# A change to a kernel

A Trainium2 kernel in raw Bass. Each change is traced through the code before it is run; then its result is given, and at the end why.

## The inputs

From the reference program:

~~~python
D_MODEL = 1024
BATCH = 1
SEQ = 512
DEPTH = 1
ATT_GROUPS = ((128, 1), (512, 4), (2048, 16))
ATT_HEADS_PER_GROUP = 4
ATT_HEADS = ATT_HEADS_PER_GROUP * len(ATT_GROUPS)
ATT_HEAD_DIM = 128
ATT_BLOCK = 128
ATT_W = ATT_HEADS * ATT_HEAD_DIM
ATT_OUT_W = ATT_HEADS_PER_GROUP * ATT_HEAD_DIM
RET_HEADS = 4
RET_QK_DIM = D_MODEL // RET_HEADS
RET_V_DIM = 2 * D_MODEL // RET_HEADS
RET_QK_W = RET_HEADS * RET_QK_DIM
RET_V_W = RET_HEADS * RET_V_DIM
RET_CHUNK = 128
D_FF = 4 * D_MODEL
IN_SPLITS = (ATT_W, ATT_W, ATT_W, RET_QK_W, RET_QK_W, RET_V_W, RET_V_W, D_MODEL, D_MODEL)
IN_W = sum(IN_SPLITS)
EPS = 1e-6
DEPTH_2 = 2
N_A_LAYERS = DEPTH_2 // 2
N_B_LAYERS = DEPTH_2 - N_A_LAYERS
EXPAND = 2
CONV_D = EXPAND * D_MODEL
CONV_WIDTH = 3
N_HEADS = 16
HEAD_DIM = D_MODEL // N_HEADS
N_KV_GROUPS = 4
HEADS_PER_GROUP = N_HEADS // N_KV_GROUPS
ATTN_D = N_HEADS * HEAD_DIM
KV_D = N_KV_GROUPS * HEAD_DIM
N_BRANCH = 3
N_KV_STREAMS = 6
ROT_DIM = HEAD_DIM // 4
N_LOCAL = 2
def setup_inputs(seed=0):
    out = dict(first_inputs(seed))
    for name, value in second_inputs(seed + 1).items():
        if name != "x":
            out[name + "_2"] = value
    return out
def setup_inputs(seed=0):
    import zlib
    import numpy as np
    out = dict(_drawn_inputs(seed))
    spreads = {}
    factors = {'norm1_g': 2.975,
     'q_norm_g': 8.0,
     'k_norm_g': 8.0,
     'ret_gn_g': 7.076,
     'ret_gn_b': 7.146,
     'norm2_g': 2.84,
     'a_norm_2': 21.392,
     'kv_norm_2': 64.0,
     'cmp_pos_k_2': 64.0,
     'cmp_w1_k_2': 27.696,
     'cmp_w2_k_2': 28.568,
     'cmp_pos_v_2': 124.109,
     'b_norm_2': 64.0,
     'final_norm_2': 162.093,
     'w_kv_2': 3.305,
     'cmp_w1_v_2': 8.0,
     'cmp_w2_v_2': 6.757,
     'b_w_in_2': 3.22,
     'b_w_out_2': 3.173}
    for name, (base, spread) in spreads.items():
        noise = np.random.default_rng([zlib.crc32(name.encode()), seed]).standard_normal(out[name].shape)
        drawn = base * np.exp(spread * noise) if base else spread * noise
        out[name] = jnp.asarray(drawn.astype(out[name].dtype))
    for name, factor in factors.items():
        out[name] = (out[name] * factor).astype(out[name].dtype)
    return out
~~~

## The kernel

This version passes the check below. Parts that the changes do not touch are left out, as marked.

~~~python
from contextlib import ExitStack
import numpy as np
import concourse.bass as bass
from concourse import mybir
F32 = mybir.dt.float32
F32R = mybir.dt.float32r
BF16 = mybir.dt.bfloat16
ALU = mybir.AluOpType
ACT = mybir.ActivationFunctionType
AX = mybir.AxisListType.X
S = 512
D = 1024
# ... lines 13 to 113 left out
def lay_out():
# ... lines 115 to 118 left out
    def ret_qk(h):
        for part, off in (("rq", 4608), ("rk", 5632)):
# ... lines 121 to 123 left out
    def ret_v(h):
        rows(("rv", h), "w_in", 0, 6656 + h * 512, ("x", 0), "out_d")
    ret_qk(0)
    ret_v(0)
    for h in range(4):
# ... lines 129 to 139 left out
        for c in range(2):
            chunk(("pb", h, c), "w_proj_b", h * 512, 4, c * 512, 512)
            for j in range(4):
                col(("pb", h, c, j), ("pb", h, c), j * 128, 4, ("or", h), "out_d" if h else "out_a")
# ... lines 144 to 218 left out
    SLOT.append(_halves[0] if _c[0] in HALF else _next // 2)
# ... lines 220 to 263 left out
def squared(s, k):
    return [("square", s, k)] + ([("sum_split", s)] if k == 7 else [])
# ... lines 266 to 270 left out
def rooted(s, key, after):
# ... lines 272 to 274 left out
    at = ROOT[s]
    return o[:n] + flat(t[:at]) + [("sum_squares", s), ("root", s)] + o[n:] + flat(t[at:])
# ... lines 277 to 300 left out
def ret_qk_steps(h):
    return flat([steps((part, h, j)) for part in ("rq", "rk") for j in range(2)])
def sevens(s, groups):
    out, later = [], {}
    for i, (f, g, n) in enumerate(products(groups)):
# ... lines 306 to 311 stand in the diff
        c = PIECE_OF.get(n)
        if c:
            out.append(("cv_sum" if f in CONV else "piece_sum", f, g, c))
        out += after_chunk(("seven", f, g, n))
        if (f, g, n) == ("z", 3, 2):
# ... lines 317 to 335 left out
def make_order():
    o = [("warm", i) for i in range(WARM[0])]
    for b in range(2):
        o += [("warm", i) for i in range(WARM[0], WARM[1])] if b else []
        o += [("x_norm", b)] + [(what, b, j) for what in ("turn_x", "x_gain", "x_in", "x_low") for j in range(2)]
    o += [("warm", i) for i in range(WARM[1], WARM[2])]
    for k in range(4):
        o += [("w_part", k)] + [("mm", ("q", 0, b), k) for b in range(2)]
    o += [("x_norm", b) for b in (2, 3)]
    o += [(what, 2, j) for j in range(4) for what in ("turn_x", "x_in", "x_low")]
# ... lines 346 to 348 left out
    for g in range(3):
        for part in "qk":
            at = len(main) if main[16:] else 0
            main += row_steps(part, g)[0 if main[16:] else 16:]
            extra += [(at + ATT["norm", part, g, b], ("norm_qk", part, g, b)) for b in range(4)]
# ... lines 354 to 361 left out
    extra.append((at + ATT["log"], ("mix_log",), ("mix_zero",)))
    extra.append((at + ATT["pick"], ("mix_pick",), ("mix_sum",), *[("mix_parts", g) for g in range(3)]))
    for h in range(4):
        extra.append((at + ATT["mix", h], *[("mix", h, g) for g in range(3)], ("mix_add", h)))
    extra += [(ATT["turned", k], ("x_turn", k)) for k in range(8)]
    main += ret_qk_steps(0) + row_steps("rv", 0) + flat([steps(("rg", 0, 0, j)) for j in range(2)])
    o += placed(main, extra)
    o.append(("end", "att"))
    for h in range(4):
        main = flat([steps(("rg", h, c, j)) for c in range(0 if h else 1, 2) for j in range(2)])
        extra = [(RET["decay", h, kb], ("decay", h, kb)) for kb in range(4)] + [(RET["next", h], ("next_decay", h))]
        extra += [(RET["parts", h, kb], ("decay_parts", h, kb)) for kb in range(4)]
# ... lines 374 to 378 left out
        extra += [(RET["gated", h, jj], ("gated_ret", h, jj), ("gated_mul", h, jj), ("gated_low", h, jj)) for jj in range(4)]
        main += flat([steps(("pb", h, c, j)) for c in range(2) for j in range(4)])
        if h < 3:
            main += row_steps("rv", h + 1)
        o += placed(main, extra)
    o.append(("end", "ret"))
    o += [("x_again",)] + [("split_oa", h) for h in range(4)]
# ... lines 386 to 394 left out
    o.append(("end", "mix"))
# ... lines 396 to 411 left out
    o += [("norm", 4, k) for k in range(9)]
# ... lines 413 to 508 left out
ATT = {("norm", "q", 0, 0): 30, ("turn", "q", 0, 0): 51, ("norm", "q", 0, 1): 33, ("turn", "q", 0, 1): 54,
       ("norm", "q", 0, 2): 40, ("turn", "q", 0, 2): 56, ("norm", "q", 0, 3): 42, ("turn", "q", 0, 3): 59,
       ("norm", "k", 0, 0): 19, ("turn", "k", 0, 0): 37, ("norm", "k", 0, 1): 30, ("turn", "k", 0, 1): 40,
       ("norm", "k", 0, 2): 34, ("turn", "k", 0, 2): 41, ("norm", "k", 0, 3): 35, ("turn", "k", 0, 3): 59,
# ... lines 513 to 515 left out
       ("norm", "q", 1, 0): 19, ("turn", "q", 1, 0): 39, ("norm", "q", 1, 1): 23, ("turn", "q", 1, 1): 46,
       ("norm", "q", 1, 2): 28, ("turn", "q", 1, 2): 54, ("norm", "q", 1, 3): 31, ("turn", "q", 1, 3): 63,
       ("norm", "k", 1, 0): 24, ("turn", "k", 1, 0): 39, ("norm", "k", 1, 1): 32, ("turn", "k", 1, 1): 42,
       ("norm", "k", 1, 2): 36, ("turn", "k", 1, 2): 43, ("norm", "k", 1, 3): 37, ("turn", "k", 1, 3): 49,
# ... lines 520 to 522 left out
       ("norm", "q", 2, 0): 26, ("turn", "q", 2, 0): 45, ("norm", "q", 2, 1): 26, ("turn", "q", 2, 1): 49,
       ("norm", "q", 2, 2): 29, ("turn", "q", 2, 2): 51, ("norm", "q", 2, 3): 38, ("turn", "q", 2, 3): 54,
       ("norm", "k", 2, 0): 26, ("turn", "k", 2, 0): 41, ("norm", "k", 2, 1): 28, ("turn", "k", 2, 1): 41,
       ("norm", "k", 2, 2): 32, ("turn", "k", 2, 2): 41, ("norm", "k", 2, 3): 34, ("turn", "k", 2, 3): 45,
# ... lines 527 to 529 left out
       "lse": 63, "pick": 68, ("mix", 0): 86, ("mix", 1): 100, ("mix", 2): 103, ("mix", 3): 108,
# ... lines 531 to 547 left out
ROOT = {1: 3, 2: 3, 3: 0}
# ... lines 549 to 578 left out
STRETCHES['', 'att'] = {
    "tensor": {
# ... lines 581 to 601 left out
        319: [('mix_pick',)], 326: [('probs', 10, 0)], 339: [('values', 8)], 341: [('mix', 0, 1)],
        342: [('mix', 3, 1)], 346: [('mix', 3, 2), ('mix', 0, 2)], 349: [('mix', 1, 1)],
        352: [('mix', 2, 1), ('mix', 0, 0)], 353: [('mix', 1, 2)], 355: [('mix', 3, 0)], 359: [('mix', 2, 0)],
        363: [('mix', 1, 0)], 365: [('values', 10)], 368: [('mix', 2, 2)],
    },
    "scalar": [
        ('x_norm', 0), ('x_norm', 1), ('w_part', 0), ('x_in', 0, 0), ('w_part', 1), ('w_part', 2),
        ('x_in', 1, 0), ('x_norm', 2), ('x_norm', 3), ('w_part', 3), ('x_in', 2, 0),
        ('w_piece', ('q', 0, 1), 0), ('x_in', 2, 1), ('x_in', 0, 1), ('x_turn', 2), ('x_turn', 1),
        ('w_piece', ('q', 0, 1), 1), ('w_piece', ('q', 0, 1), 2), ('x_in', 1, 1), ('w_piece', ('q', 0, 1), 3),
        ('w', 2), ('x_in', 2, 2), ('x_in', 2, 3), ('q', 0, 1), ('q', 0, 0), ('norm_qk', 'q', 0, 1),
        ('norm_qk', 'q', 0, 0), ('q', 0, 2), ('q', 0, 3), ('norm_qk', 'q', 0, 2), ('w', 3), ('x_turn', 0),
        ('norm_qk', 'q', 0, 3), ('x_turn', 5), ('turn_qk', 'q', 0, 2), ('k', 0, 1), ('k', 0, 0), ('w', 4),
        ('x_turn', 6), ('turn_qk', 'q', 0, 0), ('norm_qk', 'k', 0, 0), ('k', 0, 2), ('norm_qk', 'k', 0, 2),
        ('k', 0, 3), ('norm_qk', 'k', 0, 1), ('w', 5), ('norm_qk', 'k', 0, 3), ('turn_qk', 'k', 0, 0),
        ('w', 6), ('v', 0, 1), ('v', 0, 0), ('x_turn', 4), ('exps', 0), ('x_turn', 3), ('w', 7), ('v', 0, 2),
        ('x_turn', 7), ('normed', 0), ('turn_qk', 'k', 0, 2), ('exps', 1), ('normed', 1), ('w', 8),
        ('q', 1, 0), ('probs', 0, 1), ('q', 1, 1), ('v', 0, 3), ('q', 1, 2), ('norm_qk', 'q', 1, 0),
        ('norm_qk', 'q', 1, 2), ('w', 9), ('norm_qk', 'q', 1, 1), ('probs', 1, 0), ('probs', 0, 0),
        ('q', 1, 3), ('norm_qk', 'q', 1, 3), ('probs', 1, 1), ('turn_qk', 'q', 1, 2), ('exps', 2), ('w', 10),
        ('values', 1), ('k', 1, 0), ('values', 0), ('k', 1, 1), ('norm_qk', 'k', 1, 1), ('k', 1, 2),
        ('norm_qk', 'k', 1, 0), ('norm_qk', 'k', 1, 2), ('w', 11), ('k', 1, 3), ('exps', 3), ('normed', 2),
        ('norm_qk', 'k', 1, 3), ('turn_qk', 'q', 1, 0), ('probs', 2, 1), ('normed', 3), ('v', 1, 1), ('w', 12),
        ('v', 1, 0), ('turn_qk', 'k', 1, 0), ('w', 13), ('v', 1, 2), ('probs', 3, 0), ('probs', 2, 0),
        ('probs', 3, 1), ('w', 14), ('exps', 5), ('v', 1, 3), ('exps', 4), ('q', 2, 0), ('normed', 5),
        ('turn_qk', 'k', 1, 2), ('values', 3), ('probs', 5, 0), ('q', 2, 1), ('norm_qk', 'q', 2, 0),
        ('q', 2, 2), ('q', 2, 3), ('w', 15), ('values', 2), ('norm_qk', 'q', 2, 2), ('norm_qk', 'q', 2, 1),
        ('norm_qk', 'q', 2, 3), ('normed', 4), ('probs', 4, 0), ('exps', 7), ('k', 2, 0), ('w', 16),
        ('k', 2, 1), ('turn_qk', 'q', 2, 0), ('norm_qk', 'k', 2, 1), ('k', 2, 2), ('k', 2, 3),
        ('norm_qk', 'k', 2, 0), ('turn_qk', 'q', 2, 2), ('w', 17), ('norm_qk', 'k', 2, 2),
        ('norm_qk', 'k', 2, 3), ('values', 5), ('values', 4), ('exps', 6), ('turn_qk', 'k', 2, 2),
        ('normed', 7), ('normed', 6), ('w', 18), ('turn_qk', 'k', 2, 0), ('probs', 6, 0), ('exps', 8),
        ('normed', 8), ('probs', 7, 0), ('v', 2, 1), ('v', 2, 0), ('exps', 9), ('normed', 9), ('v', 2, 2),
        ('w', 19), ('v', 2, 3), ('exps', 11), ('probs', 9, 0), ('values', 6), ('rq', 0, 0), ('values', 7),
        ('normed', 11), ('probs', 8, 0), ('w', 20), ('exps', 10), ('normed', 10), ('rk', 0, 0), ('values', 9),
        ('mix_log',), ('probs', 11, 0), ('rq', 0, 1), ('values', 11), ('w', 21), ('mix_pick',), ('w', 22),
        ('probs', 10, 0), ('values', 8), ('rv', 0, 0), ('rk', 0, 1), ('rv', 0, 3), ('rv', 0, 1), ('rv', 0, 2),
        ('w', 23), ('rg', 0, 0, 0), ('values', 10), ('w', 24), ('rg', 0, 0, 1),
    ],
    "vector": [
        ('x_norm', 0), ('x_gain', 0, 0), ('x_norm', 1), ('x_low', 0, 0), ('x_gain', 1, 0), ('w_part', 0),
        ('x_low', 1, 0), ('w_part', 1), ('w_part', 2), ('x_norm', 2), ('x_norm', 3), ('w_part', 3),
        ('x_gain', 0, 1), ('x_low', 2, 0), ('w_piece', ('q', 0, 1), 0), ('x_low', 2, 1), ('x_gain', 1, 1),
        ('x_low', 0, 1), ('w_piece', ('q', 0, 1), 1), ('w_piece', ('q', 0, 1), 2), ('x_low', 1, 1),
        ('w_piece', ('q', 0, 1), 3), ('x_low', 2, 2), ('w', 2), ('x_low', 2, 3), ('x_turn', 1), ('x_turn', 2),
        ('x_turn', 3), ('q', 0, 0), ('q', 0, 1), ('norm_qk', 'q', 0, 1), ('norm_qk', 'q', 0, 0), ('q', 0, 2),
        ('norm_qk', 'q', 0, 2), ('q', 0, 3), ('norm_qk', 'q', 0, 3), ('w', 3), ('k', 0, 0), ('w', 4),
        ('x_turn', 7), ('k', 0, 1), ('x_turn', 5), ('k', 0, 2), ('norm_qk', 'k', 0, 0), ('norm_qk', 'k', 0, 1),
        ('turn_qk', 'q', 0, 1), ('k', 0, 3), ('norm_qk', 'k', 0, 2), ('x_turn', 0), ('norm_qk', 'k', 0, 3),
        ('w', 5), ('turn_qk', 'q', 0, 3), ('turn_qk', 'k', 0, 1), ('w', 6), ('scores', 0, 0),
        ('turn_qk', 'k', 0, 3), ('x_turn', 6), ('scores', 0, 1), ('normed', 0), ('scores', 1, 0),
        ('x_turn', 4), ('scores', 1, 1), ('w', 7), ('normed', 1), ('w', 8), ('q', 1, 0), ('q', 1, 2),
        ('scores', 2, 0), ('q', 1, 1), ('norm_qk', 'q', 1, 0), ('norm_qk', 'q', 1, 1), ('q', 1, 3),
        ('norm_qk', 'q', 1, 3), ('w', 9), ('norm_qk', 'q', 1, 2), ('scores', 3, 0), ('scores', 2, 1),
        ('turn_qk', 'q', 1, 1), ('scores', 3, 1), ('w', 10), ('k', 1, 1), ('k', 1, 0), ('normed', 2),
        ('norm_qk', 'k', 1, 1), ('k', 1, 2), ('norm_qk', 'k', 1, 0), ('w', 11), ('norm_qk', 'k', 1, 2),
        ('k', 1, 3), ('turn_qk', 'q', 1, 3), ('normed', 3), ('norm_qk', 'k', 1, 3), ('w', 12), ('w', 13),
        ('scores', 4, 0), ('turn_qk', 'k', 1, 1), ('scores', 5, 0), ('normed', 4), ('normed', 5), ('q', 2, 0),
        ('w', 14), ('q', 2, 1), ('q', 2, 2), ('norm_qk', 'q', 2, 0), ('turn_qk', 'k', 1, 3), ('q', 2, 3),
        ('w', 15), ('norm_qk', 'q', 2, 1), ('norm_qk', 'q', 2, 2), ('norm_qk', 'q', 2, 3), ('scores', 7, 0),
        ('turn_qk', 'q', 2, 1), ('k', 2, 0), ('scores', 6, 0), ('normed', 7), ('k', 2, 1), ('w', 16),
        ('turn_qk', 'q', 2, 3), ('norm_qk', 'k', 2, 0), ('k', 2, 2), ('norm_qk', 'k', 2, 1), ('k', 2, 3),
        ('norm_qk', 'k', 2, 2), ('w', 17), ('norm_qk', 'k', 2, 3), ('normed', 6), ('turn_qk', 'k', 2, 1),
        ('turn_qk', 'k', 2, 3), ('scores', 8, 0), ('normed', 8), ('w', 18), ('scores', 9, 0), ('normed', 9),
        ('scores', 11, 0), ('normed', 11), ('w', 19), ('scores', 10, 0), ('rq', 0, 0), ('normed', 10),
        ('rk', 0, 0), ('w', 20), ('rq', 0, 1), ('mix_log',), ('mix_pick',), ('w', 21), ('mix_zero',),
        ('mix_sum',), ('mix_parts', 1), ('w', 22), ('mix', 0, 1), ('mix_parts', 2), ('rk', 0, 1),
        ('mix_parts', 0), ('mix', 3, 1), ('mix', 3, 2), ('rv', 0, 0), ('mix', 1, 1), ('mix', 0, 2),
        ('mix', 0, 0), ('mix', 2, 1), ('mix', 1, 2), ('rv', 0, 3), ('mix_add', 0), ('mix', 3, 0), ('rv', 0, 2),
        ('w', 23), ('rv', 0, 1), ('mix', 2, 0), ('mix', 1, 0), ('mix_add', 1), ('mix_add', 3), ('mix', 2, 2),
# ... lines 672 to 674 left out
STRETCHES['att', 'ret'] = {
    "tensor": {
        5: [('decay', 0, 1)], 10: [('decay', 0, 0)], 12: [('decay', 0, 3), ('decay', 0, 2)],
        18: [('ret', 0, 0)], 22: [('ret', 0, 2), ('ret', 0, 1), ('ret', 0, 3)], 31: [('gated_ret', 0, 2)],
        32: [('gated_ret', 0, 3)], 35: [('gated_ret', 0, 0)], 36: [('gated_ret', 0, 1)],
        72: [('decay', 1, 0), ('decay', 1, 3), ('decay', 1, 2)], 87: [('decay', 1, 1)], 118: [('ret', 1, 0)],
        120: [('ret', 1, 3)], 133: [('ret', 1, 2)], 138: [('ret', 1, 1)], 147: [('gated_ret', 1, 3)],
        148: [('gated_ret', 1, 2)], 151: [('gated_ret', 1, 0)], 168: [('gated_ret', 1, 1)],
        180: [('decay', 2, 0)], 219: [('decay', 2, 3), ('decay', 2, 2)], 227: [('decay', 2, 1)],
        249: [('ret', 2, 1), ('ret', 2, 0)], 255: [('ret', 2, 2)], 261: [('ret', 2, 3)],
        269: [('gated_ret', 2, 1)], 271: [('gated_ret', 2, 2)], 276: [('gated_ret', 2, 0)],
        287: [('gated_ret', 2, 3)], 316: [('decay', 3, 0)], 330: [('decay', 3, 1)],
        332: [('decay', 3, 3), ('decay', 3, 2)], 385: [('ret', 3, 1)], 390: [('ret', 3, 0)],
        397: [('ret', 3, 3)], 405: [('ret', 3, 2)], 420: [('gated_ret', 3, 1)], 421: [('gated_ret', 3, 2)],
        426: [('gated_ret', 3, 3)], 445: [('gated_ret', 3, 0)],
    },
    "scalar": [
        ('decay_parts', 0, 0), ('w', 25), ('decay_parts', 0, 2), ('decay_parts', 0, 3), ('rg', 0, 1, 1),
        ('decay_parts', 0, 1), ('ret', 0, 0), ('next_decay', 0), ('ret', 0, 2), ('ret', 0, 1), ('ret', 0, 3),
        ('rg', 0, 1, 0), ('gated_ret', 0, 2), ('w', 26), ('rq', 1, 0), ('gated_ret', 0, 3), ('rq', 1, 1),
        ('gated_ret', 0, 1), ('gated_ret', 0, 0), ('rk', 1, 0), ('pb', 0, 0, 0), ('w', 27), ('rk', 1, 1),
        ('w', 28), ('pb', 0, 1, 1), ('pb', 0, 0, 1), ('pb', 0, 0, 2), ('pb', 0, 0, 3), ('pb', 0, 1, 0),
        ('pb', 0, 1, 2), ('w', 29), ('decay_parts', 1, 0), ('pb', 0, 1, 3), ('decay_parts', 1, 2), ('w', 30),
        ('rv', 1, 2), ('decay_parts', 1, 1), ('rv', 1, 0), ('rv', 1, 1), ('rv', 1, 3), ('w', 31),
        ('ret', 1, 0), ('decay_parts', 1, 3), ('rg', 1, 0, 1), ('w', 32), ('ret', 1, 2), ('ret', 1, 1),
        ('ret', 1, 3), ('next_decay', 1), ('rg', 1, 1, 1), ('rg', 1, 0, 0), ('w', 33), ('rg', 1, 1, 0),
        ('rq', 2, 0), ('w', 34), ('gated_ret', 1, 2), ('gated_ret', 1, 0), ('rq', 2, 1), ('rk', 2, 0),
        ('gated_ret', 1, 1), ('gated_ret', 1, 3), ('rk', 2, 1), ('w', 35), ('w', 36), ('decay_parts', 2, 0),
        ('w', 37), ('rv', 2, 1), ('w', 38), ('rv', 2, 2), ('rv', 2, 0), ('decay_parts', 2, 3),
        ('decay_parts', 2, 1), ('rv', 2, 3), ('w', 39), ('decay_parts', 2, 2), ('ret', 2, 1), ('ret', 2, 0),
        ('rg', 2, 0, 1), ('ret', 2, 3), ('ret', 2, 2), ('w', 40), ('rg', 2, 0, 0), ('rg', 2, 1, 0), ('w', 41),
        ('rg', 2, 1, 1), ('w', 42), ('gated_ret', 2, 2), ('next_decay', 2), ('rq', 3, 1), ('gated_ret', 2, 0),
        ('gated_ret', 2, 3), ('gated_ret', 2, 1), ('rq', 3, 0), ('rk', 3, 1), ('rk', 3, 0), ('w', 43),
        ('w', 44), ('decay_parts', 3, 1), ('w', 45), ('w', 46), ('rv', 3, 2), ('decay_parts', 3, 0),
        ('rv', 3, 0), ('w', 47), ('rv', 3, 1), ('rv', 3, 3), ('decay_parts', 3, 2), ('ret', 3, 1), ('w', 48),
        ('decay_parts', 3, 3), ('w', 49), ('rg', 3, 1, 0), ('rg', 3, 1, 1), ('rg', 3, 0, 0), ('ret', 3, 2),
        ('rg', 3, 0, 1), ('ret', 3, 3), ('ret', 3, 0), ('ga', 0, 1), ('ga', 0, 0), ('w', 50), ('ga', 1, 1),
        ('w', 51), ('ga', 2, 0), ('ga', 1, 0), ('ga', 2, 1), ('gated_ret', 3, 2), ('w', 52),
        ('gated_ret', 3, 3), ('gated_ret', 3, 1), ('gated_ret', 3, 0), ('ga', 3, 1), ('w', 53), ('ga', 3, 0),
        ('w', 54), ('w', 55),
    ],
    "vector": [
        ('decay', 0, 1), ('decay', 0, 0), ('decay', 0, 3), ('decay', 0, 2), ('decay_parts', 0, 0),
        ('decay_parts', 0, 2), ('ret', 0, 0), ('decay_parts', 0, 1), ('decay_parts', 0, 3), ('ret_norm', 0, 0),
        ('ret', 0, 1), ('ret', 0, 2), ('ret_norm', 0, 1), ('ret_norm', 0, 2), ('ret', 0, 3),
        ('ret_norm', 0, 3), ('w', 25), ('gated_ret', 0, 2), ('gated_ret', 0, 3), ('gated_ret', 0, 0),
        ('gated_mul', 0, 2), ('gated_mul', 0, 3), ('gated_mul', 0, 0), ('gated_ret', 0, 1),
        ('gated_mul', 0, 1), ('w', 26), ('gated_low', 0, 0), ('gated_low', 0, 2), ('gated_low', 0, 1),
        ('rk', 1, 0), ('gated_low', 0, 3), ('rq', 1, 0), ('rq', 1, 1), ('w', 27), ('rk', 1, 1),
        ('decay', 1, 0), ('w', 28), ('decay', 1, 1), ('w', 29), ('decay', 1, 2), ('w', 30),
        ('decay_parts', 1, 1), ('decay', 1, 3), ('rv', 1, 2), ('rv', 1, 1), ('decay_parts', 1, 0),
        ('rv', 1, 3), ('decay_parts', 1, 2), ('rv', 1, 0), ('ret', 1, 0), ('decay_parts', 1, 3), ('w', 31),
        ('ret_norm', 1, 0), ('ret', 1, 2), ('w', 32), ('ret_norm', 1, 2), ('ret', 1, 3), ('ret', 1, 1),
        ('ret_norm', 1, 3), ('ret_norm', 1, 1), ('gated_ret', 1, 0), ('gated_ret', 1, 2), ('w', 33),
        ('gated_ret', 1, 3), ('gated_mul', 1, 2), ('gated_mul', 1, 0), ('w', 34), ('gated_low', 1, 2),
        ('gated_mul', 1, 3), ('gated_ret', 1, 1), ('rq', 2, 1), ('gated_mul', 1, 1), ('rk', 2, 0),
        ('gated_low', 1, 1), ('gated_low', 1, 0), ('rq', 2, 0), ('gated_low', 1, 3), ('rk', 2, 1),
        ('pb', 1, 0, 0), ('decay', 2, 0), ('w', 35), ('pb', 1, 0, 1), ('pb', 1, 1, 1), ('pb', 1, 0, 2),
        ('pb', 1, 0, 3), ('w', 36), ('pb', 1, 1, 3), ('pb', 1, 1, 0), ('pb', 1, 1, 2), ('w', 37),
        ('decay', 2, 1), ('decay', 2, 3), ('w', 38), ('rv', 2, 1), ('decay', 2, 2), ('decay_parts', 2, 0),
        ('rv', 2, 2), ('rv', 2, 0), ('decay_parts', 2, 1), ('rv', 2, 3), ('ret', 2, 1), ('w', 39),
        ('decay_parts', 2, 2), ('decay_parts', 2, 3), ('ret', 2, 0), ('ret_norm', 2, 1), ('ret', 2, 3),
        ('ret_norm', 2, 0), ('ret', 2, 2), ('ret_norm', 2, 3), ('ret_norm', 2, 2), ('w', 40),
        ('gated_ret', 2, 2), ('gated_ret', 2, 0), ('gated_mul', 2, 2), ('w', 41), ('gated_mul', 2, 0),
        ('gated_ret', 2, 1), ('gated_ret', 2, 3), ('gated_mul', 2, 1), ('w', 42), ('gated_mul', 2, 3),
        ('rq', 3, 0), ('gated_low', 2, 3), ('rq', 3, 1), ('gated_low', 2, 2), ('gated_low', 2, 1),
        ('gated_low', 2, 0), ('w', 43), ('rk', 3, 0), ('rk', 3, 1), ('pb', 2, 0, 2), ('pb', 2, 0, 0),
        ('pb', 2, 0, 1), ('w', 44), ('decay', 3, 0), ('pb', 2, 1, 2), ('pb', 2, 0, 3), ('pb', 2, 1, 1),
        ('decay', 3, 1), ('pb', 2, 1, 0), ('w', 45), ('w', 46), ('pb', 2, 1, 3), ('decay_parts', 3, 1),
        ('decay_parts', 3, 0), ('decay', 3, 3), ('w', 47), ('rv', 3, 0), ('rv', 3, 3), ('rv', 3, 1),
        ('decay', 3, 2), ('rv', 3, 2), ('ret', 3, 0), ('ret', 3, 1), ('ret_norm', 3, 1), ('decay_parts', 3, 2),
        ('decay_parts', 3, 3), ('w', 48), ('ret', 3, 3), ('w', 49), ('ret', 3, 2), ('ret_norm', 3, 0),
        ('ret_norm', 3, 2), ('ret_norm', 3, 3), ('gated_ret', 3, 1), ('w', 50), ('gated_ret', 3, 2), ('w', 51),
        ('gated_mul', 3, 2), ('gated_ret', 3, 3), ('gated_mul', 3, 3), ('gated_low', 3, 3),
# ... lines 749 to 961 left out
    def tell(self, name, *key, by=1):
        self.count[name] = self.count.get(name, 0) + by
        self.at[name, *key] = self.count[name]
        self.newest = name, self.count[name]
        return self.sem(name), by
    def told(self, name, *key):
        return self.sem(name), self.at[name, *key] if self.counted else 1
# ... lines 969 to 977 left out
    def wait_ge(self, sem, value):
        if self.passed.get(id(sem), 0) < value:
            self.passed[id(sem)] = value
            if self.e is not None:
                self.e.wait_ge(sem, value)
class Counted:
    def then_inc(self, sem, by):
        return self
# ... lines 986 to 997 left out
        before = self.held.get(b)
# ... lines 999 to 1003 left out
def program(nc, ctx, a, out):
    S_ = Signals(nc, ctx)
    tell, told, ended = S_.tell, S_.told, S_.ended
# ... lines 1007 to 1018 left out
    rs = sb("rs", [128, S])
# ... lines 1020 to 1146 left out
    cu, rs2, cv_out = xT[:, 0:4, :], xT[:, 4, :], tmp25
# ... lines 1148 to 1157 left out
    def cv_piece(t, c):
        N, T = (int(x) - 1 for x in c)
# ... lines 1160 to 1166 left out
    def cv_free(f, q, c):
        fresh = [("hold", 7), ("sum_square", 2, 7), ("x_sum", 2, 7)]
        if f == "c":
            return [cv_taps(q - 1, c)] if q else fresh
        if (f, c) in (("u", "11"), ("u", "21"), ("u", "22"), ("b", "11"), ("b", "21")):
            old = {("u", "11"): ("z", "22"), ("u", "21"): ("z", "21"), ("u", "22"): ("b", "22"), ("b", "11"): ("z", "12"),
                   ("b", "21"): ("b", "21")}[f, c]
            return [cv_done(old[0], q - 1, old[1])] if q else fresh
        old = {("b", "22"): ("z", "11"), ("z", "11"): ("u", "22"), ("z", "12"): ("b", "11"), ("z", "21"): ("u", "21"),
               ("z", "22"): ("u", "11")}[f, c]
        return [cv_done(old[0], q, old[1])]
# ... lines 1178 to 1198 left out
    def h_part(t, g, piece):
        n, T = (int(x) - 1 for x in piece)
        return t[:, g * 4 + n * 2:g * 4 + n * 2 + 2, T * 256:(T + 1) * 256]
    def rs_half(piece, r=rs):
        T = int(piece[1]) - 1
# ... lines 1204 to 1307 left out
    def tensor(e):
# ... lines 1309 to 1325 left out
        def sum_squares(s):
            bank = take("ssq", ("ssq", s), ("root", s))
            w.wait_ge(*told("square", 0, "ones"))
# ... lines 1329 to 1331 left out
        def mm(key, k):
# ... lines 1333 to 1349 left out
            elif ready == "hl":
                for event in h_pieces(xs[1], k):
                    w.wait_ge(*told(*event))
            elif ready == "cyl":
                for event in cy_pieces(k):
                    w.wait_ge(*told(*event))
# ... lines 1356 to 1452 left out
        def mix_pick():
# ... lines 1454 to 1460 left out
        def mix(h, g):
# ... lines 1462 to 1465 left out
        def decay(h, kb):
            n = S - 128 * kb
            bank = take("aux", ("decay", h, kb), ("out_d", "decay", h, kb))
            for j in range(2):
                w.wait_ge(*told("out_d", ("rq", h, j)))
                w.wait_ge(*told("out_d", ("rk", h, j)))
# ... lines 1472 to 1476 left out
        def ret(h, qb):
            vh, vl = ret_values(h)
            bank = take("aux", ("ret", h, qb), ("oN", h, qb))
            for kb in range(qb + 1):
                w.wait_ge(*told("out_d", ("rv", h, kb)))
# ... lines 1482 to 1486 left out
        def gated_ret(h, jj):
# ... lines 1488 to 1492 left out
        def turn_rs():
            bank = take("aux", ("turn_rs",), ("rsn",))
            w.wait_ge(*told("rs", 3))
# ... lines 1496 to 1569 left out
        def scores_n(u):
            p, qb, n, i0, cnt = UNITS[u]
            qs = slice(qb * 128, qb * 128 + 128)
            N = (qb + 1) * 128
# ... lines 1574 to 1584 left out
        def masks_n(u):
            p, qb, n, i0, cnt = UNITS[u]
            N = (qb + 1) * 128
# ... lines 1588 to 1620 left out
    def scalar(e):
# ... lines 1622 to 1633 left out
        def w_(j):
# ... lines 1635 to 1654 left out
        def shot(f, g, n):
            piece = SHOT[n]
            w.wait_ge(*told("tile", ("seven", f, g, n)))
            if f in CONV:
                for event in cv_free(f, g, piece):
                    w.wait_ge(*told(*event))
# ... lines 1661 to 1679 left out
        def w_part(k):
# ... lines 1681 to 1683 left out
        def x_norm(b):
# ... lines 1685 to 1704 left out
        def x_turn(k):
# ... lines 1706 to 1718 left out
        def sum_split(s):
            w.wait_ge(*told("sum_square", s, 7))
            w.wait_ge(*told(*x_done(s, (WO[5], 7, 5)[s - 1])))
            e.copy(rsl1[:, 0, :], tmp[5][:, :]).then_inc(*tell("square", s, "hi"))
        def square(s, k):
            if (s, k) == (1, 0):
                w.wait_ge(*told("vec", "ones"))
                e.copy(ones_r[:, :], ones[:, :]).then_inc(*tell("square", 0, "ones"))
# ... lines 1727 to 1738 left out
            elif s == 3:
                for event in (*cy_pieces(12), *cy_pieces(14)):
                    w.wait_ge(*told(*event))
            act(tmp[i % 2 if i else 5][:, :], xT[:, k, :], ACT.Square).then_inc(*tell("square", s, k))
        def root(s):
# ... lines 1744 to 1751 left out
            act(rs[:, :], bank_of("ssq", ("ssq", s))[:, :], ACT.Sqrt, bias=eps[:, 0:1], scale=1.0 / D).then_inc(
                *tell("root", s))
        def norm(s, k):
# ... lines 1755 to 1757 left out
            w.wait_ge(*told("norm", s, k))
# ... lines 1759 to 1765 left out
        def rv(h, b):
            key = ("rv", h, b)
# ... lines 1768 to 1781 left out
        def k_(*key):
            square_qk("k", *key)
        def norm_qk(*key):
# ... lines 1785 to 1827 left out
        def mix_log():
# ... lines 1829 to 1833 left out
        def mix_pick():
# ... lines 1835 to 1842 left out
        def rq(h, j):
            ret_qk("rq", h, j)
        def rk(h, j):
            ret_qk("rk", h, j)
        def decay_parts(h, kb):
# ... lines 1848 to 1869 left out
        def gated_ret(h, jj):
            w.wait_ge(*told("gated_r", h, jj))
            if h:
                w.wait_ge(*told("tile", ("pb", h - 1, 1, 3)))
# ... lines 1874 to 1879 left out
        def pb(h, c, j):
            key, f = ("pb", h, c, j), c * 4 + j
# ... lines 1882 to 1885 left out
        def split_oa(h):
# ... lines 1887 to 1922 left out
        def cv_tap(q, N):
            for j in range(2):
                f, t = q * 4 + N * 2 + j, N * 2 + j
                for T in (1, 2):
                    c = f"{N + 1}{T}"
# ... lines 1928 to 1973 left out
        def compressed_v():
# ... lines 1975 to 1977 left out
            for x in range(4):
                r = slice(32 * x, 32 * x + 32)
# ... lines 1980 to 2070 left out
        def split_o(p, qb):
            c = slice(qb * 128, qb * 128 + 128)
# ... lines 2073 to 2099 left out
        follow("scalar", exps, normed, exps_n,
               part, shot, piece, w_, w_part, w_piece, x_norm, x_in, x_turn, x_again, x_raw, sum_split, square, root, norm, v, rv, q, k_, norm_qk, turn_qk, probs, values, mix_log, mix_pick, rq, rk,
               decay_parts, next_decay, rg, ret, gated_ret, ga, pb, split_oa, gb, pa, wo, down, cv_tap, cv_silu, cv_hi, ao, nsa_consts, fold, vsw, gate,
               hidden, compressed_v, nq_, cmp_scores, cmp_turn, split_k, split_q, turn_n, gather, nz, silu, split_o,
               final_gain, x_out, bo, bo_end, end)
    def vector(e):
# ... lines 2106 to 2113 left out
        def w_part(k):
            w.wait_ge(*told("hi_part", k))
            c = slice(k * 512, (k + 1) * 512)
            e.tensor_tensor(wl[0][:, c], raw[0][:, c], wh[0][:, c], ALU.subtract).then_inc(
                *(tell("lo", SPLIT[0]) if k == 3 else tell("lo_part", k)))
        def x_norm(b):
            w.wait_ge(*told("sd", "x", b))
            e.reciprocal(xr[:, b, 2:3], xr[:, b, 1:2]).then_inc(*tell("rc", "x", b))
            w.wait_ge(*told("rc", "x", b))
            e.tensor_scalar(xs[:, b, :], xn[:, b, :], xr[:, b, 2:3], None, ALU.mult).then_inc(*tell("xs", b))
        def x_gain(b, j):
# ... lines 2125 to 2130 left out
        def x_low(b, j):
            w.wait_ge(*told("xh", 0, b, j))
            if b < 2:
                at = slice(4 * j, 4 * j + 4), slice(b * 128, (b + 1) * 128)
# ... lines 2135 to 2141 left out
        def x_turn(k):
# ... lines 2143 to 2149 left out
        def sum_split(s):
            w.wait_ge(*told("square", s, "hi"))
            e.tensor_tensor(rsl1[:, 1, :], tmp[5][:, :], rsl1[:, 0, :], ALU.subtract).then_inc(*tell("sum_square", s, "lo"))
        def square(s, k):
            i = at_of(s, k)
            if i:
                w.wait_ge(*told("square", s, k))
                if i == 1:
                    w.wait_ge(*told("square", s, 0))
# ... lines 2159 to 2161 left out
        def w_(j):
# ... lines 2163 to 2166 left out
            m.then_inc(*tell("lo", name))
        def w_piece(name, x):
            s, c = WSLOT[name], slice(x * 512, x * 512 + 512)
            w.wait_ge(*told("hi", name, x))
            e.tensor_tensor(wl[s][:, c], raw[SLOT[PLACE[name]]][:, c], wh[s][:, c], ALU.subtract).then_inc(
# ... lines 2172 to 2183 stand in the diff
                w.wait_ge(*told("vec", "ones"))
                w.wait_ge(*told(*x_event(3, k)))
                if k >= 3:
                    w.wait_ge(*told("xl", s, k - 3))
                else:
                    w.wait_ge(*told("rope", "k", 1, 1))
                stt(tmp[2 + k % 3][:, :], xT[:, k, :], v_("b_norm_2", k), rs[:, :], ALU.mult,
                    ALU.mult).then_inc(*tell("norm", s, k))
# ... lines 2192 to 2202 left out
        def k_(*key):
            sum_qk("k", *key)
        def norm_qk(*key):
# ... lines 2206 to 2208 left out
            e.reciprocal(qs[:, b, 8:12], qs[:, b, 4:8]).then_inc(*tell("rc", "qk", *key))
# ... lines 2210 to 2226 left out
        def scores(H, j):
# ... lines 2228 to 2232 left out
            c = slice(H * 4, H * 4 + 4)
# ... lines 2234 to 2252 left out
        def normed(H):
            c = slice(H * 4, H * 4 + 4)
            w.wait_ge(*told("exp", H))
            e.reciprocal(rden[:, c], den[:, c]).then_inc(*tell("rc", "att", H))
        def mix_log():
# ... lines 2258 to 2265 left out
        def mix_pick():
# ... lines 2267 to 2279 left out
        def mix_sum():
# ... lines 2281 to 2287 left out
            e.reciprocal(M[0:4, :], M[0:4, :]).then_inc(*tell("mix_m", "z", 2))
# ... lines 2289 to 2298 left out
        def mix(h, g):
# ... lines 2300 to 2315 left out
        def rv(h, b):
            key = ("rv", h, b)
# ... lines 2318 to 2321 left out
        def rq(h, j):
            ret_qk("rq", h, j)
        def rk(h, j):
            ret_qk("rk", h, j)
# ... lines 2326 to 2335 left out
        def decay_parts(h, kb):
# ... lines 2337 to 2346 left out
        def ret_norm(h, qb):
            b, bank = bn[:, qb, :], bank_of("aux", ("ret", h, qb))
            w.wait_ge(*told("sd", "bn", h, qb))
            e.reciprocal(b[:, 9:10], b[:, 8:9]).then_inc(*tell("rc", "bn", h, qb))
# ... lines 2351 to 2353 left out
        def gated_ret(h, jj):
            f, t2 = h * 4 + jj, gated[:, jj, :]
            w.wait_ge(*told("oN_turned", h, jj))
            if h:
                w.wait_ge(*told("tile", ("pb", h - 1, 1, 3)))
            e.tensor_scalar(t2, bank_of("aux", ("gated_ret", h, jj))[:, :], v_("ret_gn_g", f), v_("ret_gn_b", f),
# ... lines 2360 to 2368 left out
        def pb(h, c, j):
            if h:
                key, f = ("pb", h, c, j), c * 4 + j
                w.wait_ge(*told("tile", key))
                w.wait_ge(*told("out_d" if h > 1 else "out_a", ("pb", h - 1, c, j)))
                e.tensor_tensor(yb[:, f, :], yb[:, f, :], tile_bank(key)[:, :], ALU.add).then_inc(*tell("out_d", key))
        def split_oa(h):
            w.wait_ge(*told("oah", h))
            e.tensor_tensor(oal[:, h, :], oa[:, h, :], oah[:, h, :], ALU.subtract).then_inc(*tell("oal", h))
        def gb(c, j):
            key, f = ("gb", c, j), c * 2 + j
            w.wait_ge(*told("out_a", key))
            w.wait_ge(*told("out_d", ("pb", 3, f // 4, f % 4)))
# ... lines 2382 to 2395 left out
        def add_x(key, k, s, gname):
# ... lines 2397 to 2403 left out
            else:
                w.wait_ge(*told("square", 1, k))
# ... lines 2406 to 2413 left out
            else:
                for event in ([("orl", 3, 3)], [("hl", 1, 3, x) for x in ("11", "12", "21", "22")] + [("hl", 1, 2, "11")],
                              [*cy_pieces(12), *cy_pieces(14)])[s - 1]:
                    w.wait_ge(*told(*event))
# ... lines 2418 to 2467 left out
        def piece_sum(f, g, c):
# ... lines 2469 to 2472 left out
            if c != "12":
                w.wait_ge(*told("shot", f, g, {"11": 1, "22": 5, "21": 6}[c]))
                e.tensor_tensor(t[:, :], bank, t[:, :], ALU.add if c == "11" else ALU.subtract).then_inc(
                    *tell("st_out", f, g, c))
            elif piece_before(f, g, c):
# ... lines 2478 to 2484 stand in the diff
                w.wait_ge(*told("st_out", f, g, c))
                stt(two(t[:, :]), two(t[:, :]), 0.0, rs_half(c), ALU.max, ALU.mult).then_inc(*tell("st_out", f, g, c, "relu"))
        def piece_low(f, g, c):
            w.wait_ge(*told("hh", f, g, c))
            e.tensor_tensor(h_part(hl, g, c), two(shot_place(g, c)[:, :]), h_part(hh, g, c), ALU.subtract).then_inc(
                *tell("hl", f, g, c))
        def cv_sum(f, q, c):
            n, into = {"12": (3, "12"), "11": (2, "11"), "22": (5, "21"), "21": (4, "21")}[c]
            bank = two(bank_of("st" + into, ("st", f, q, into))[:, :])
            w.wait_ge(*told("tile", ("seven", f, q, n)))
            if c != "12":
                w.wait_ge(*told("shot", f, q, {"11": 1, "22": 5, "21": 6}[c]))
# ... lines 2497 to 2503 stand in the diff
                w.wait_ge(*told("st_out", "c", q, c))
                m = e.tensor_tensor(cv_piece(cu, c), cv_piece(cu, c), bank, ALU.mult)
            elif f == "b":
# ... lines 2507 to 2513 stand in the diff
        def cv_use(f, q, c):
            if f == "c":
                return
            t = cv_place(f, c)
            w.wait_ge(*told("st_out", f, q, c))
            if f == "u":
                w.wait_ge(*told("scaled", "c", q, c))
                m = e.tensor_tensor(cv_piece(cu, c), cv_piece(cu, c), t, ALU.mult)
            elif f == "b":
# ... lines 2523 to 2529 stand in the diff
            for x in (1, 2):
                for j in range(2):
                    f, t = q * 4 + N * 2 + j, cv_out[:, N * 2 + j, x:S]
                    w.wait_ge(*(told("z_silu", "tap", f) if x == 1 else told("conv", f, 1)))
                    stt(t, cu[:, N * 2 + j, 0:S - x], v_("a_conv_w_2", 32 - 16 * x + f), t, ALU.mult, ALU.add).then_inc(
# ... lines 2535 to 2548 left out
        def cmp_in(n, p):
            key = (("ck", "cv")[n], p)
            w.wait_ge(*told("tile", key))
            w.wait_ge(*told("rs", 3))
            if n:
                w.wait_ge(*told("ab", 0, p))
            e.tensor_tensor(tmp[p][:, :], tile_bank(key)[:, :], rs[:, :], ALU.mult).then_inc(*tell("out_d", key))
# ... lines 2556 to 2576 left out
        def key_in(n, p):
# ... lines 2578 to 2581 left out
            stt(t[:, :], tile_bank(key)[:, :], NSA_SCALE, rs[:, :], ALU.mult, ALU.mult).then_inc(*tell("out_d", key))
# ... lines 2583 to 2603 left out
        def compressed_k():
# ... lines 2605 to 2607 left out
            for f in range(2):
                h = slice(64 * f, 64 * f + 64)
# ... lines 2610 to 2615 left out
        def compressed_v():
            bank = bank_of("aux_k", ("cmp_v",))
            w.wait_ge(*told("vc_hi"))
            for x in range(4):
                r = slice(32 * x, 32 * x + 32)
# ... lines 2621 to 2624 left out
        def gates():
            w.wait_ge(*told("gates"))
            e.tensor_copy(rs[:, 0:192], bank_of("aux_k", ("gates",))[:, 0:192]).then_inc(
# ... lines 2628 to 2662 left out
        def cmp_norm(p, qb):
# ... lines 2664 to 2675 left out
            e.reciprocal(wt[:, 16:24], wt[:, 8:16]).then_inc(*tell("cmp_den", p, qb, 2))
# ... lines 2677 to 2691 left out
        def split_q(p, qb):
            c = slice(qb * 128, qb * 128 + 128)
# ... lines 2694 to 2707 left out
        def rate(u):
# ... lines 2709 to 2713 left out
            e.reciprocal(wt[:, 2, :, c:c + cnt], wt[:, 1, :, c:c + cnt]).then_inc(*tell("rc", "nsa", u))
# ... lines 2715 to 2737 left out
        def gate_o(p, qb):
            c = slice(qb * 128, qb * 128 + 128)
# ... lines 2740 to 2746 left out
        def split_o(p, qb):
            c = slice(qb * 128, qb * 128 + 128)
# ... lines 2749 to 2763 left out
        def bo_rc(b):
            w.wait_ge(*told("sd", "fin", b))
            e.reciprocal(ss[:, b, 6:7], ss[:, b, 5:6]).then_inc(*tell("rc", "fin", b))
        def bo_end(b):
            w.wait_ge(*told("rc", "fin", b))
            w.wait_ge(*told("fg"))
            stt(fin(b, 1), xo(b, 1), ss[:, b, 6:7], final_gains[1], ALU.mult, ALU.mult).then_inc(*tell("ssum", "fin", b))
# ... lines 2771 to 2777 stand in the diff
    def pool(e):
        w = Queue(e)
        def rate(u):
            p, qb, n, i0, cnt = UNITS[u]
            N, wt = (qb + 1) * 128, box(p, qb)
# ... lines 2783 to 2811 left out
        for each in SUM_STEPS:
            sum_weights(*each)
        def hold(k):
            w.wait_ge(*told("out_d", ("down", 1, k, 0)))
            e.dma_start(x_hold[k], xT[:, k, :]).then_inc(*tell("hold", k, by=16))
# ... lines 2817 to 2823 stand in the diff
            w.wait_ge(*(told("st_out", "b", q, c) if c == "12" else told("st_out", "b", q, c, "use")))
            t = cv_piece(cv_out, c)
            e.tensor_tensor(t, t, rs_half(c), ALU.mult).then_inc(*tell("scaled", "b", q, c))
        def back(x):
            w.wait_ge(*(told("hold", "back", 4) if x else told("hold", 7)))
            for event in ([("conv", "cy", 3, "11"), ("conv", "cy", 3, "22"), ("conv", "cy", 3, "21"), ("st_out", "b", 3, "22", "use")] if x else
                          [cv_taps(3, "11"), cv_taps(3, "21"), ("st_out", "c", 3, "12"), ("scaled", "c", 3, "21")]):
                w.wait_ge(*told(*event))
# ... lines 2832 to 2915 left out
def kernel(**inputs):
# ... lines 2917 to 2927 left out
    for n in VECS:
        x = _np.asarray(inputs[n])
        if n.startswith("cmp_pos"):
            cols += [_np.concatenate([x.T, x.T], 0)]
        else:
            cols += [x.reshape(-1, 128).T]
# ... lines 2934 to 2943 left out
~~~

## The check

Each version is built for the chip and then run in the instruction-level simulator with its race detector on. The run must end, and the outputs must be finite and agree with the reference within bounds. A version can fail by a data race, a semaphore race, a deadlock, NaN or inf, wrong values, a read of memory that it has not written, or a refusal by the build. The simulator fills memory that was never written with NaN and refuses most reads of bytes that still belong to an earlier tile.

## Change 1, to the kernel above

~~~diff
--- before.py
+++ after.py
@@ -306,6 +306,8 @@
         out.append(("seven", f, g, n))
         if i == ROOT.get(s):
             out += [("sum_squares", s), ("root", s)]
+        if s and i == ROOT[s] + 3:
+            out.append(("root_rest", s))
         out += later.pop(i, [])
         if n in (2, 6, 5):
             out.append(("shot", f, g, 1 if n == 2 else n))
@@ -2172,12 +2174,20 @@
                 *tell("lo", name, x))
         def root(s):
             w.wait_ge(*told("root", s))
-            e.reciprocal(rs[:, :], rs[:, :]).then_inc(*tell("rs", s))
+            if s == 3:
+                e.reciprocal(rs[:, :], rs[:, :]).then_inc(*tell("rs", s))
+            else:
+                root_half(s, 1)
+        def root_rest(s):
+            root_half(s, 2)
+        def root_half(s, T):
+            c = slice(T * 256 - 256, T * 256)
+            e.reciprocal(rs[:, c], rs[:, c]).then_inc(*tell("rs", s, T))
             if s == 2:
-                w.wait_ge(*told("rs", 2))
+                w.wait_ge(*told("rs", 2, T))
                 for event in (("hold", 7), ("sum_square", 2, 7), ("x_sum", 2, 7)):
                     w.wait_ge(*told(*event))
-                e.tensor_tensor(rs2, rs[:, :], rs[:, :], ALU.mult).then_inc(*tell("rs2"))
+                e.tensor_tensor(rs2[:, c], rs[:, c], rs[:, c], ALU.mult).then_inc(*tell("rs2", T))
         def norm(s, k):
             if k < 8:
                 w.wait_ge(*told("rs", 3))
@@ -2478,7 +2488,7 @@
                 w.wait_ge(*told("hl", *piece_before(f, g, c)))
             else:
                 w.wait_ge(*told("ssq", 1))
-            w.wait_ge(*told("rs", 1))
+            w.wait_ge(*told("rs", 1, int(c[1])))
             if c == "12":
                 stt(two(t[:, :]), two(bank), 0.0, rs_half(c), ALU.max, ALU.mult).then_inc(*tell("st_out", f, g, c))
             else:
@@ -2497,7 +2507,7 @@
                 t = cv_place(f, c)
                 m = e.tensor_tensor(t, bank, t, ALU.add if c == "11" else ALU.subtract)
             elif f == "c":
-                for event in (*cv_free(f, q, c), ("rs2",)):
+                for event in (*cv_free(f, q, c), ("rs2", int(c[1]))):
                     w.wait_ge(*told(*event))
                 m = e.tensor_tensor(cv_piece(cu, c), bank, rs_half(c, rs2), ALU.mult)
             elif f == "u":
@@ -2507,7 +2517,7 @@
                 w.wait_ge(*told(*cv_taps(q, c)))
                 m = e.tensor_tensor(cv_piece(cv_out, c), cv_piece(cv_out, c), bank, ALU.mult)
             else:
-                for event in (*cv_free(f, q, c), ("rs", 2)):
+                for event in (*cv_free(f, q, c), ("rs", 2, int(c[1]))):
                     w.wait_ge(*told(*event))
                 m = e.tensor_tensor(cv_place(f, c), bank, rs_half(c), ALU.mult)
             m.then_inc(*tell("st_out", f, q, c))
@@ -2523,7 +2533,7 @@
                 w.wait_ge(*told(*cv_taps(q, c)))
                 m = e.tensor_tensor(cv_piece(cv_out, c), cv_piece(cv_out, c), t, ALU.mult)
             else:
-                w.wait_ge(*told("rs", 2))
+                w.wait_ge(*told("rs", 2, int(c[1])))
                 m = e.tensor_tensor(t, t, rs_half(c), ALU.mult)
             m.then_inc(*tell("st_out", f, q, c, "use"))
         def cv_tap(q, N):
@@ -2771,7 +2781,7 @@
         def end(phase):
             S_.close(phase, "dve")
         follow("vector", normed, mix_zero, mix_sum, mix_parts, mix_add, ret_norm, gated_mul, gated_low, pa_low, low, part, piece_sum, piece_low, cv_sum, cv_use, cv_tap, cv_mul, cv_low, place, cmp_norm, exps_n,
-               x_gain, x_low, x_turn, w_part, w_piece, x_norm, sum_split, square, w_, root, norm, q, k_, norm_qk, turn_qk, scores, mix_log, mix_pick, mix, rq, rk, rv, decay, decay_parts, ret, gated_ret, pb, split_oa,
+               x_gain, x_low, x_turn, w_part, w_piece, x_norm, sum_split, square, w_, root, root_rest, norm, q, k_, norm_qk, turn_qk, scores, mix_log, mix_pick, mix, rq, rk, rv, decay, decay_parts, ret, gated_ret, pb, split_oa,
                gb, pa, wo, down, ao, nsa_consts, ck, cv, turn_rs, ks, kw, rope_k, hidden, compressed_k,
                compressed_v, gates, nq_, rope_q, cmp_scores, cmp_turn, split_k, split_q, rate, turn_n, gather, gate_o,
                split_o, bo, bo_gain, bo_rc, bo_end, end)
@@ -2817,7 +2827,7 @@
         def cv_use(f, q, c):
             if f == "c":
                 w.wait_ge(*told("st_out", "c", q, c))
-                w.wait_ge(*told("rs2"))
+                w.wait_ge(*told("rs2", 2))
                 t = cv_piece(cu, c)
                 e.tensor_tensor(t, t, rs_half(c, rs2), ALU.mult).then_inc(*tell("scaled", "c", q, c))
         def cv_rs(q, c):
~~~

### Trace

1. The hunks in order.
   - `sevens`: adds the step `("root_rest", s)` when `i == ROOT[s] + 3`.
   - Vector `root`: for s = 3 the full [128, 512] reciprocal stays. Otherwise `root_half(s, 1)` runs, and `root_rest` runs `root_half(s, 2)`. It touches `rs`, `rs2` (in `xT[:, 4, :]`) and the counters "rs" and "rs2".
   - `piece_sum`: waits on `("rs", 1, int(c[1]))`.
   - `cv_sum` for c: waits on `("rs2", int(c[1]))`.
   - `cv_sum` for z: waits on `("rs", 2, int(c[1]))`.
   - Vector `cv_use` for z: the same key.
   - `follow("vector", ...)`: `root_rest` is added to the handlers.
   - Pool `cv_use` for c: waits on `("rs2", 2)`.

2. Placement of the new step. `ROOT = {1: 3, 2: 3, 3: 0}`, so s = 1 and s = 2 put root at i = 3 and root_rest at i = 6. Trips: at i = 0 nothing is added; at i = 3 `sum_squares` and `root`; at i = 6 `root_rest`; at the last i nothing. The guard `if s and` keeps a falsy s away from `ROOT[s]`. Could s = 3 come through here and run `root_half(3, 2)`? The printed `rooted` inserts its own `("sum_squares", s), ("root", s)` using `at = ROOT[s]`, and `norm(s, k)` waits on the literal `told("rs", 3)`, which fits that path. The calls of `sevens` are left out, so this closes only as far as the printed lines go.

3. Counter values. `tell` does `self.count[name] = self.count.get(name, 0) + by`, and the semaphore belongs to the name. In vector order "rs" is raised by (1,1), (1,2), (2,1), (2,2), 3, giving 1, 2, 3, 4, 5 where it was 1, 2, 3. `told("rs", 3)` reads `self.at["rs", 3]`, now 5, so the readers in `norm`, `cmp_in` and `turn_rs` move with it. "rs2" gets 1 and 2. All increments of both names come from the Vector queue, one writer each, so a threshold cannot be met by a different engine's increment.

4. Halves against pieces. `rs_half` takes `T = int(piece[1]) - 1` and, as in `h_part`, a half is `T * 256:(T + 1) * 256`. Pieces "11" and "21" therefore read columns 0 to 255; "12" and "22" read 256 to 511. `root_half` with T = 1 gives `slice(0, 256)`, and T = 2 gives `slice(256, 512)`. `int(c[1])` of "12" is 2 and of "21" is 1. Key and columns agree for all four.

5. Self-wait in `root_half`. For s = 2 the reciprocal tells ("rs", 2, T), then `w.wait_ge(*told("rs", 2, T))` stands before the multiply reads `rs[:, c]`. The Trainium skill's Vector page warns that a same-engine read after write is not safe without a semaphore; this one exists. The three waits on ("hold", 7), ("sum_square", 2, 7) and ("x_sum", 2, 7) stand ahead of both halves of the `rs2` write, so the old contents of `xT[:, 4, :]` are covered for each. None of the three names a product of the conv stage, and the old code met them at the earlier place, i = 3.

6. Can the vector queue meet a T = 2 wait before `root_rest`? The piece sums "12" and "22" follow n = 3 and n = 5 ("12": (3, "12"), "22": (5, "21")). In `sevens` the root_rest append precedes the `piece_sum`/`cv_sum` append of the same i, so a T = 2 piece at i = 6 is late enough. One at i = 3, 4 or 5 that waits for half 2 on Vector would wait ahead of its own producer on one in-order queue, and hang. The order that `products` yields is left out. The passing code does show that no piece finishes before i = 3: the same loop would have put its wait for ("rs", 1) before root. Whether a T = 2 piece falls at 3 to 5 is not settled by that.

7. More on that order from the printed lines. "11" needs product 2 and the copy of product 1, since `("shot", f, g, 1 if n == 2 else n)` is appended after 2. "22" uses bank st21 after product 5 and shot 5; "21" uses the same bank after product 4 and shot 6. The "12" sum uses st12 with no shot, so its bank holds a whole sum finished by product 3. A finished "12" and "22" need several earlier products each, while "11" needs the fewest. That fits "11" being early and T = 2 being later, as the offset of three expects, but it is no proof. The suspicion remains as a risk and not a shown fault.

8. Is the vector order taken from an explicit list that lacks `root_rest`? The printed lists cover ('', 'att') and ('att', 'ret'), which contain no `("root", s)`. Any list for the sevens stages is left out, as is `follow`. No fault can be shown here.

9. `piece_sum`, all branches. The wait on ("rs", 1, T) stands before the `if c == "12"`, so both `stt` calls that read `rs_half(c)` are behind it. The non-"12" path first combines into `t`, which does not read `rs`, then waits on its own `st_out`. Covered.

10. `cv_sum` and `cv_use`. The c product reads `rs_half(c, rs2)` behind ("rs2", T). The z product reads `rs_half(c)` behind ("rs", 2, T) in both places. The u and b branches multiply by bank or `t` only.

11. Pool readers. `cv_use` for c now waits on ("rs2", 2), value 2, which also covers half 1 since value 1 is raised earlier on the same queue; for a T = 1 piece this is only later than necessary. `cv_rs` reads `rs_half(c)` of `rs` and waits only on st_out of b. Does that reach half 2? `root_half(2, 2)` makes the Vector queue itself pass ("rs", 2, 2); if b's `cv_sum` is issued after it, its increment carries that completion. The Vector step of b that it waits for (`cv_sum` for "12", `cv_use` for the other pieces) also waits on `cv_taps(q, c)`, and the taps read `cu`, which c made from both rs2 halves: `cv_tap` uses the span `0:S - x` across the halves. This closes on that chain.

12. Overwriting `rs`. Scalar `root` for s = 2 writes the whole tile; s = 1 readers are Vector piece sums, and half 2's reciprocal precedes them in its queue. The waits inside scalar `root` (lines 1744 to 1751) are left out. Both reciprocal halves wait on `told("root", s)`, half 2 through Vector program order after half 1, so neither reads ahead of the Sqrt.

13. Legality. Slices of 256 fp32 in SBUF, in place with identical input and output, and partition start 0: legal for reciprocal and tensor_tensor on Vector. `rs2[:, c]` slices a [128, 512] view. No new memory is taken.

14. Weighing. Every printed reader of a half carries a wait for that half or a chain to it, and the counters stay with one writer. The riskiest new access is a T = 2 read of `rs` by `piece_sum`; it is closed by `w.wait_ge(*told("rs", 1, int(c[1])))`. The remaining danger is a hang if a "12" or "22" piece comes before i = 6, or a missing list entry, neither shown by printed lines. The forecast is a pass.

Verdict before the run: it passes the check (chance of passing: 70 in 100).

### Result

The version deadlocked.

~~~text
DeadlockException: Deadlock detected!
simulate(): machine quiescent with 63 timeline(s) still parked — deadlock:
  core 0 I-13572: parked on SemWait { wait: SyncWait { sync_type: semaphore, id: 108, ant_name: Some("tile"), wait_mode: sem_ge_imm, wait_value: Some(230), wait_reg: None }, receive_overhead_ns: 8 }
  core 0 I-16459: parked on SemWait { wait: SyncWait { sync_type: semaphore, id: 227, ant_name: Some("scaled"), wait_mode: sem_ge_imm, wait_value: Some(1), wait_reg: None }, receive_overhead_ns: 7 }
[cut]
~~~

## Trying a fix

I-16459 waits for "scaled" >= 1, the first increment of that counter. Only Pool's `cv_use` and `cv_rs` are printed as raising it, and Pool's c step comes first. The printed waiter is Vector's `cv_use` for u, `told("scaled", "c", q, c)`. The changed Pool line `told("rs2", 2)` holds even a T = 1 piece until `root_rest(2)`, which Vector reaches at i = 6. The likely ring: Vector stops on the u piece before `root_rest`, Pool waits for "rs2" 2, and `root_rest` stands behind the stopped wait. I-13572, on "tile" >= 230, is likely downstream; the message is cut there. The Pool step reads only `rs_half(c, rs2)`, so it needs that half's count, as the Vector readers already have. The other printed keys follow `c[1]`.

~~~diff
--- before.py
+++ after.py
@@ -2828,5 +2828,5 @@
             if f == "c":
                 w.wait_ge(*told("st_out", "c", q, c))
-                w.wait_ge(*told("rs2", 2))
+                w.wait_ge(*told("rs2", int(c[1])))
                 t = cv_piece(cu, c)
                 e.tensor_tensor(t, t, rs_half(c, rs2), ALU.mult).then_inc(*tell("scaled", "c", q, c))
~~~

A T = 1 c piece can now be scaled once "rs2" reaches 1, inside `root`, so Vector gets "scaled" 1 and goes on to `root_rest`. The two halves are disjoint columns, so the earlier Pool read meets no write, and no count changes. The risk is the left-out order: a T = 2 piece wanted before i = 6 would still hang. The s = 1 stage seems to have run through with the same offset, which favours a pass. Chance of passing: 80 in 100.

The patched version passed the check.

The pass confirms that the Pool wait closed the cycle and that i = 6 is early enough for the waits on half 2; the patched version was not run on a chip. It does not confirm the queue positions, which the try inferred from left-out lines. The patch cures the fault and gives up nothing of the split. "The printed waiter" is too narrow: Pool `back` also waits on `("scaled", "c", 3, "21")`.

## Why change 1 failed

Queue order decides the case: a wait at the head of an in-order queue holds back whatever stands behind it, a producer that another engine needs included. The rule comes from the code's waits and from the Trainium skill's PSUM page, by which VectorE and GpSimdE queues are strict FIFO. Before the change one `tell("rs2")` in `root` at i = 3 served both halves, so for "rs2" Pool needed nothing from Vector later than `root`. A chip would hang on the same cycle; not run.

The trace in hindsight. Step 11 went wrong. It saw `w.wait_ge(*told("rs2", 2))` and closed it with "for a T = 1 piece this is only later than necessary". That assumed a stronger wait is harmless and never asked what Vector waits for from Pool in the meantime. Step 10 named the u branch only as not reading `rs`, and so passed over its wait on "scaled".

Step 6 asked for a hang, but only for Vector waiting on itself with T = 2; a cycle through Pool with T = 1 was not visited. Step 14 carried this on: it named only an early T = 2 piece and a missing list entry as the remaining danger. The purpose of the split, to let T = 1 pieces run before the second half, made such a piece before `root_rest` the expected case.

Step 11's support for `cv_rs` rests on `cv_taps`, whose lines are left out; the patched version leaves that handler as it is and passes. Step 12 has half 2's reciprocal precede all the s = 1 piece sums on the Vector queue; the waits require that only of the T = 2 sums, and the split exists to let T = 1 sums go first. Step 6's inference that no piece finishes before i = 3 holds for `piece_sum` alone, since by the printed branches `cv_sum` waits on neither "rs" nor "rs2" for pieces other than "12".

To carry over. When a signal is split into an early and a late part, check each waiter for the part it truly needs, and follow every over-strong wait on another engine back to see whether the late producer's in-order queue waits on that engine first.
